# A change to a kernel

A Trainium2 kernel in Tile for eight cores. Each change is traced through the code before it is run; then its result is given, and at the end why.

## The inputs

From the reference program:

~~~python
D_MODEL = 1024
BATCH = 1
SEQ = 512
DEPTH = 1
HEAD_DIM = 64
N_Q_HEADS = 16
N_KV_HEADS = 4
GROUP = N_Q_HEADS // N_KV_HEADS
ATTN_WIDTH = N_Q_HEADS * HEAD_DIM
KV_WIDTH = N_KV_HEADS * HEAD_DIM
WINDOW = 128
BLOCK = 128
CONV_CH = D_MODEL
CONV_WIDTH = 31
D_FF = 4 * D_MODEL
N_BUCKETS = 32
MAX_DISTANCE = 128
EPS = 1e-6
NEG = -1e30
Q_END = ATTN_WIDTH
K_END = Q_END + KV_WIDTH
V_END = K_END + KV_WIDTH
GLU_END = V_END + 2 * CONV_CH
IN_WIDTH = GLU_END + 2 * D_MODEL
kernel_name = "hybrid_swa_sink_conformer_gated_block"
_drawn_inputs = setup_float32
def setup_float32(seed: int = 0) -> dict:
    key = jax.random.key(0)
    ks = jax.random.split(key, 20)
    f32 = jnp.float32
    def nrm(k, shape, scale):
        return jax.random.normal(k, shape, f32) * scale
    L = DEPTH
    return {
        "x": nrm(ks[0], (BATCH, SEQ, D_MODEL), 1.0),
        "norm_mix_g": 1.0 + nrm(ks[1], (L, D_MODEL), 0.02),
        "w_in": nrm(ks[2], (L, D_MODEL, IN_WIDTH), D_MODEL ** -0.5),
        "q_norm_g": 1.0 + nrm(ks[3], (L, HEAD_DIM), 0.02),
        "k_norm_g": 1.0 + nrm(ks[4], (L, HEAD_DIM), 0.02),
        "attn_sinks": nrm(ks[5], (L, N_Q_HEADS), 0.5),
        "rel_bias": nrm(ks[6], (N_BUCKETS, N_Q_HEADS), 0.5),
        "w_attn_o": nrm(ks[7], (L, ATTN_WIDTH, D_MODEL), ATTN_WIDTH ** -0.5),
        "w_dw": nrm(ks[8], (L, CONV_WIDTH, CONV_CH), CONV_WIDTH ** -0.5),
        "b_dw": nrm(ks[9], (L, CONV_CH), 0.02),
        "conv_ln_g": 1.0 + nrm(ks[10], (L, CONV_CH), 0.02),
        "conv_ln_b": nrm(ks[11], (L, CONV_CH), 0.02),
        "w_conv_out": nrm(ks[12], (L, CONV_CH, D_MODEL), CONV_CH ** -0.5),
        "w_out": nrm(ks[13], (L, D_MODEL, D_MODEL), D_MODEL ** -0.5),
        "norm_mlp_g": 1.0 + nrm(ks[14], (L, D_MODEL), 0.02),
        "w_ff1": nrm(ks[15], (L, D_MODEL, D_FF), D_MODEL ** -0.5),
        "w_ff2": nrm(ks[16], (L, D_FF, D_MODEL), D_FF ** -0.5),
    }
def setup_float32(seed=0):
    import zlib
    import numpy as np
    out = dict(_drawn_inputs(seed))
    spreads = {}
    factors = {'norm_mix_g': 6.096,
     'q_norm_g': 8.0,
     'k_norm_g': 8.0,
     'attn_sinks': 41.795,
     'b_dw': 14.329,
     'conv_ln_g': 29.256,
     'conv_ln_b': 28.194,
     'norm_mlp_g': 8.787}
    for name, (base, spread) in spreads.items():
        noise = np.random.default_rng([zlib.crc32(name.encode()), seed]).standard_normal(out[name].shape)
        drawn = base * np.exp(spread * noise) if base else spread * noise
        out[name] = __import__('jax').numpy.asarray(drawn.astype(out[name].dtype))
    for name, factor in factors.items():
        out[name] = (out[name] * factor).astype(out[name].dtype)
    return out
def setup_inputs():
    return {k: jnp.asarray(v).astype(jnp.bfloat16) for k, v in setup_float32(0).items()}
~~~

## The kernel

This version passes the check below. Lines that stand in the diff are not repeated here, as marked.

~~~python
import numpy as np
import ml_dtypes
import concourse.bass as bass
from concourse import mybir
from concourse.libnrt import (
    TRN2_NUM_CORES_PER_NODE,
    PhysicalAddress,
    get_dma_mask_from_physical,
    logical_to_physical_core_id,
)
BF = mybir.dt.bfloat16
F32 = mybir.dt.float32
ALU = mybir.AluOpType
ACTF = mybir.ActivationFunctionType
AX = mybir.AxisListType
NEG = -1e30
EPS = 1e-6
def input_shard_spec():
    ax = ("core_a", "core_b", "hbm")
    return {
        "attn_sinks": (None, ax),
        "rel_bias": (None, ax),
        "w_attn_o": (None, None, "hbm"),
        "w_dw": (None, None, ax),
        "b_dw": (None, ax),
        "conv_ln_g": (None, ax),
        "conv_ln_b": (None, ax),
        "w_conv_out": (None, None, "hbm"),
        "w_out": (None, "hbm", None),
        "w_ff1": (None, None, "hbm"),
        "w_ff2": (None, None, "hbm"),
    }
def _bucket(n):
    if n < 16:
        return n
    v = 16 + int(np.float32(np.log(np.float32(n) / np.float32(16))) / np.float32(np.log(8.0)) * np.float32(16))
    return min(v, 31)
def _constants():
    c = np.zeros((32, 128), np.float32)
    for i in range(128):
        c[_bucket(127 - i), i] = 1.0
    return c.astype(ml_dtypes.bfloat16)
def kernel(tc, ins, outs):
    nc = tc.nc
    out = outs[0]
    GROUPS = [list(range(8))]
    PE, V, S, G, SY = nc.tensor, nc.vector, nc.scalar, nc.gpsimd, nc.sync
# ... lines 48 to 56 stand in the diff
            return Q.tile(shape, dt, name=name, tag=tag or name)
        xs = sb("xs", [128, 4, 1024])
# ... lines 59 to 148 stand in the diff
                V.tensor_scalar(uT[:, d, :], tpd[d // 2][:, d % 2, :], g1, None, op0=ALU.mult)
# ... lines 150 to 173 stand in the diff
        rS = sb("rS", [128, 8, 8], F32)
        rX = sb("rX", [128, 8, 128])
        rM = sb("rM", [128, 16, 128])
        rF = sb("rF", [128, 4, 1024])
        with tc.collective(replica_groups=GROUPS, shared_outs=[rO[:], rH[:], rG[:], rS[:], rX[:], rM[:], rF[:]], sems=10) as cc:
            sG, sS, sH, sO, sX0, sX1, sM0, sM1, sF0, sF1 = cc.sems
            def arms():
                for arm in tc.SwitchCoreId([mybir.EngineType.Pool], n=TRN2_NUM_CORES_PER_NODE):
                    base = arm.logical - arm.logical % 8
                    r = arm.logical % 8
                    phys = lambda q: logical_to_physical_core_id(base + q, arm.node_id_4, trn_type="TRN2")
                    def send(dst_ap, src_ap, sem, q):
                        dst = phys(q)
                        pa = PhysicalAddress.from_phys(dst)
                        cc.remote_dma(dst_ap, src_ap, remote_sem=sem, pid=pa.pnc, routing_id=pa.rid,
                                      dma_engine_mask=get_dma_mask_from_physical(arm.pa.phys, dst))
                    def incs(frm, to):
                        return bin(get_dma_mask_from_physical(phys(frm), phys(to))).count("1")
                    yield r, send, incs
            a_ps = ps("a_ps", [128, 512], tag="b6")
            g_ps = ps("g_ps", [128, 512], tag="b7")
            for k in range(8):
                PE.matmul(g_ps[:], lhsT=wi[:, k, 128:256], rhs=uT[:, k, :], start=(k == 0), stop=(k == 7))
                PE.matmul(a_ps[:], lhsT=wi[:, k, 0:128], rhs=uT[:, k, :], start=(k == 0), stop=(k == 7))
# ... lines 198 to 233 stand in the diff
            es = sb("es", [128, 8], F32)
            rden = sb("rden", [128, 8], F32)
            pr = sb("pr", [128, 2, 4, 256])
            pT = sb("pT", [128, 2, 8, 128])
            sc = [[ps(f"sc{h}{i}", [128, 2, 256], tag=f"b{2 + 2 * h + i}") for i in range(2)] for h in range(2)]
            for h in range(2):
                hs = slice(h * 64, h * 64 + 64)
                for b in range(4):
                    o = sc[h][b // 2][:, b % 2, :]
                    qv = qn[hs, b * 128:(b + 1) * 128]
                    if b == 0:
                        PE.matmul(o[:, 0:128], lhsT=ident[:], rhs=negt[:], start=True, stop=True)
                        PE.matmul(o[:, 128:256], lhsT=flip[:], rhs=bias[:, h, 128:256], start=True, stop=False)
                        PE.matmul(o[:, 128:256], lhsT=qv, rhs=kn[hs, 0:128], start=False, stop=True)
# ... lines 248 to 260 stand in the diff
                V.tensor_tensor(rden[:, hb], ssum[:, hb], es[:, hb], op=ALU.add)
# ... lines 262 to 395 stand in the diff
            S.copy(xh[:], xt[:])
            ff = sb("ff", [128, 512])
            y_ps = [ps(f"y_ps{j}", [128, 256], tag=f"b{j}") for j in range(2)]
            for k in range(16):
                for j in range(2):
                    PE.matmul(y_ps[j][:], lhsT=hm[:, k, :], rhs=w2[0][:, k, j * 256:(j + 1) * 256], start=(k == 0), stop=False)
            for j in range(2):
                for k in range(16):
                    PE.matmul(y_ps[j][:], lhsT=rM[:, k, :], rhs=w2[1][:, k, j * 256:(j + 1) * 256], start=False, stop=(k == 15))
                V.scalar_tensor_tensor(ff[:, j * 256:(j + 1) * 256], y_ps[j][:], r2[:], xh[:, j * 256:(j + 1) * 256], op0=ALU.mult, op1=ALU.add)
            for r, send, incs in arms():
                for j, s in ((0, sF0), (1, sF1)):
                    c0 = (r % 2) * 512 + j * 256
                    send(rF[:, r // 2, c0:c0 + 256], ff[:, j * 256:(j + 1) * 256], s, 0)
                if r == 0:
                    for j, s in ((0, sF0), (1, sF1)):
                        cc.wait_inc(s, sum(incs(q, 0) for q in range(8)), acquire=[rF[:, :, f * 512 + j * 256:f * 512 + j * 256 + 256] for f in range(2)])
            with tc.If(pid == 0):
                ov = out[0].rearrange("(t p) c -> p t c", p=128)
                for j in range(2):
                    for f in range(2):
                        c0 = f * 512 + j * 256
                        SY.dma_start(out=ov[:, :, c0:c0 + 256], in_=rF[:, :, c0:c0 + 256])
~~~

## The check

Each version is built for the chip and then run in the instruction-level simulator with its race detector on. The run must end, and the outputs must be finite and agree with the reference within bounds. A version can fail by a data race, a semaphore race, a deadlock, NaN or inf, wrong values, a read of memory that it has not written, or a refusal by the build. The simulator fills memory that was never written with NaN and refuses most reads of bytes that still belong to an earlier tile. Tile gives a tile its slot at its first write; tiles of one tag take their slots in the order in which the code first writes them, while other ready work may be reordered; a deadlock over slots is found when the kernel is built. The race detector takes semaphore waits and drains, with what follows from them, as order. Queue order serves between TensorE's matmuls and transposes, except in the row-tile case below; on another engine it does not order a compute instruction's write after an earlier compute instruction's read, whatever the distance. It also counts as data races, when nothing orders them, two engines on one PSUM bank and 32-partition quadrant, reads included; two matmuls from different row tiles of one tiling mode into one bank and quadrant; and two Pool instructions in which different Q7 cores both read or both write the same 16 partitions, the cores being counted from each operand's start partition. A wait on an engine's compute instruction covers its earlier compute instructions. Most reads of SBUF or PSUM bytes last written under another tensor's name are refused, padding included.

## Change 1, to the kernel above

~~~diff
--- before.py
+++ after.py
@@ -48,9 +48,12 @@
     cst_d = nc.inline_tensor(_constants(), name="cst_tab")
     scr = nc.dram_tensor("bias_scr", [2, 384], BF)
     pid = nc.partition_id()
+    fv = V.snap(V.partition_id() % 2 * 4)
+    tv = G.snap(G.partition_id() // 2)
+    fg = G.snap(G.partition_id() % 2 * 4)
     SW = tc.sbuf_pool(name="sbuf", bufs=1)
     PS = tc.psum_pool(name="psum", bufs=1)
-    with SW as P, PS as Q:
+    with SW as P, PS as Q, tc.manual_schedule():
         def sb(name, shape, dt=BF, tag=None):
             return P.tile(shape, dt, name=name, tag=tag or name)
         def ps(name, shape, dt=F32, tag=None):
@@ -59,90 +62,109 @@
         st = sb("st", [52, 128])
         for t in range(4):
             (SY if t % 2 == 0 else S).dma_start(out=xs[:, t, :], in_=ins["x"][0, t * 128:(t + 1) * 128, :])
+        S.dma_start(out=st[44:52, :], in_=ins["norm_mix_g"][0].rearrange("(k p) -> k p", p=128))
+        S.dma_start(out=st[0:31, :], in_=ins["w_dw"][0])
         wi = sb("wi", [128, 8, 768])
         wv = ins["w_in"][0].rearrange("(k p) n -> p k n", p=128)
-        SY.dma_start(out=wi[:, :, 0:128], in_=wv[:, :, bass.ds(pid * 128 + 1536, 128)])
-        SY.dma_start(out=wi[:, :, 128:256], in_=wv[:, :, bass.ds(pid * 128 + 2560, 128)])
-        S.dma_start(out=st[44:52, :], in_=ins["norm_mix_g"][0].rearrange("(k p) -> k p", p=128))
-        S.dma_start(out=st[0:31, :], in_=ins["w_dw"][0])
-        G.dma_start(out=st[31:32, :], in_=ins["b_dw"][:, :])
-        G.dma_start(out=st[32:33, :], in_=ins["conv_ln_g"][:, :])
-        G.dma_start(out=st[33:34, :], in_=ins["conv_ln_b"][:, :])
-        G.dma_start(out=st[34:35, :].rearrange("p (h d) -> p h d", h=2), in_=ins["q_norm_g"][:, :].unsqueeze(1).broadcast_to([1, 2, 64]))
-        G.dma_start(out=st[35:36, :].rearrange("p (h d) -> p h d", h=2), in_=ins["k_norm_g"][:, :].unsqueeze(1).broadcast_to([1, 2, 64]))
-        S.dma_start(out=st[36:44, :], in_=ins["norm_mlp_g"][0].rearrange("(k p) -> k p", p=128))
+        kvh = pid // 2
+        for c0, w, off in ((128, 128, pid * 128 + 2560), (0, 128, pid * 128 + 1536), (256, 128, pid * 128),
+                           (384, 64, kvh * 64 + 1024), (448, 64, kvh * 64 + 1280)):
+            SY.dma_start(out=wi[:, :, c0:c0 + w], in_=wv[:, :, bass.ds(off, w)])
         cst = sb("cst", [32, 128])
-        SY.dma_start(out=cst[:], in_=cst_d[:, :])
         relb = sb("relb", [32, 2])
-        SY.dma_start(out=relb[:], in_=ins["rel_bias"][:, :])
         snk = sb("snk", [1, 2])
-        SY.dma_start(out=snk[:], in_=ins["attn_sinks"][:, :])
-        SY.dma_start(out=wi[:, :, 256:384], in_=wv[:, :, bass.ds(pid * 128, 128)])
-        kvh = pid // 2
-        SY.dma_start(out=wi[:, :, 384:448], in_=wv[:, :, bass.ds(kvh * 64 + 1024, 64)])
-        SY.dma_start(out=wi[:, :, 448:512], in_=wv[:, :, bass.ds(kvh * 64 + 1280, 64)])
-        SY.dma_start(out=wi[:, :, 512:640], in_=wv[:, :, bass.ds(pid * 128 + 3584, 128)])
-        SY.dma_start(out=wi[:, :, 640:768], in_=wv[:, :, bass.ds(pid * 128 + 4608, 128)])
-        def loadw(name, v, k, n, pieces, tag=None):
-            w = sb(name, [128, k, n], tag=tag)
-            s = k // pieces
-            for i in range(pieces):
-                SY.dma_start(out=w[:, i * s:(i + 1) * s, :], in_=v[:, i * s:(i + 1) * s, :])
-            return w
+        for c0, w, off in ((512, 128, pid * 128 + 3584), (640, 128, pid * 128 + 4608)):
+            SY.dma_start(out=wi[:, :, c0:c0 + w], in_=wv[:, :, bass.ds(off, w)])
         def rows(a):
             return a.rearrange("(k p) n -> p k n", p=128)
-        wao = loadw("wao", rows(ins["w_attn_o"][0]), 8, 512, 4)
-        wco = loadw("wco", rows(ins["w_conv_out"][0]), 8, 512, 4)
-        wou = loadw("wou", rows(ins["w_out"][0]), 4, 1024, 4)
-        w1 = loadw("w1", rows(ins["w_ff1"][0]), 8, 2048, 8)
+        wao = sb("wao", [128, 8, 512])
+        wco = sb("wco", [128, 8, 512])
+        wou = sb("wou", [128, 4, 1024])
+        w1 = sb("w1", [128, 8, 2048])
+        w2 = [sb(f"w2{j}", [128, 16, 512]) for j in range(2)]
+        for k in range(8):
+            SY.dma_start(out=wao[:, k, :], in_=rows(ins["w_attn_o"][0])[:, k, :])
+        for k in range(8):
+            SY.dma_start(out=wco[:, k, :], in_=rows(ins["w_conv_out"][0])[:, k, :])
+        for k in range(8):
+            h = slice(k % 2 * 512, k % 2 * 512 + 512)
+            SY.dma_start(out=wou[:, k // 2, h], in_=rows(ins["w_out"][0])[:, k // 2, h])
+        for c0, c1 in ((0, 768), (768, 1536), (1536, 2048)):
+            for k in range(8):
+                SY.dma_start(out=w1[:, k, c0:c1], in_=rows(ins["w_ff1"][0])[:, k, c0:c1])
         w2v = rows(ins["w_ff2"][0])
         fh = pid % 2
-        w2 = []
         for j in range(2):
-            w = sb(f"w2{j}", [128, 16, 512])
-            for i in range(8):
-                SY.dma_start(out=w[:, 2 * i:2 * i + 2, :], in_=w2v[:, bass.ds((fh if j == 0 else (1 - fh)) * 16 + 2 * i, 2), :])
-            w2.append(w)
+            i = 0
+            for n in [1, 2] * 5 + [1]:
+                SY.dma_start(out=w2[j][:, i:i + n, :], in_=w2v[:, bass.ds((fh if j == 0 else (1 - fh)) * 16 + i, n), :])
+                i += n
+        wz = sb("wz", [128, 512], tag="f0")
+        V.memset(wz[:], 0.0)
         ones = sb("ones", [128, 128])
-        ident = sb("ident", [128, 128])
-        G.memset(ones[:], 1.0)
-        G.affine_select(out=ident[:], in_=ones[:], pattern=[[-1, 128]], compare_op=ALU.is_equal, fill=0.0, base=0, channel_multiplier=1)
-        flip = sb("flip", [128, 128])
+        V.memset(ones[:], 1.0)
+        epst = sb("epst", [128, 1], F32)
+        V.memset(epst[:], EPS)
         negt = sb("negt", [128, 128])
         V.memset(negt[:], NEG)
         rv = sb("rv", [2, 384])
         V.memset(rv[:], NEG)
         hp = sb("hp", [128, 542])
         V.memset(hp[:, 0:30], 0.0)
-        nhalf = sb("nhalf", [128, 12], F32)
-        V.memset(nhalf[:], -0.5)
-        def rsqrt(o, i, n):
-            G.tensor_scalar(o, i, EPS, None, op0=ALU.add)
-            G.tensor_tensor(o, o, nhalf[:, 0:n], op=ALU.pow)
+        ident = sb("ident", [128, 128])
+        G.affine_select(out=ident[:], in_=ones[:], pattern=[[-1, 128]], compare_op=ALU.is_equal, fill=0.0, base=0, channel_multiplier=1)
+        G.dma_start(out=st[31:32, :], in_=ins["b_dw"][:, :])
+        G.dma_start(out=st[32:33, :], in_=ins["conv_ln_g"][:, :])
+        G.dma_start(out=st[33:34, :], in_=ins["conv_ln_b"][:, :])
+        G.dma_start(out=st[34:35, :].rearrange("p (h d) -> p h d", h=2), in_=ins["q_norm_g"][:, :].unsqueeze(1).broadcast_to([1, 2, 64]))
+        G.dma_start(out=st[35:36, :].rearrange("p (h d) -> p h d", h=2), in_=ins["k_norm_g"][:, :].unsqueeze(1).broadcast_to([1, 2, 64]))
+        G.dma_start(out=st[36:44, :], in_=ins["norm_mlp_g"][0].rearrange("(k p) -> k p", p=128))
+        G.dma_start(out=relb[:], in_=ins["rel_bias"][:, :])
+        G.dma_start(out=snk[:], in_=ins["attn_sinks"][:, :])
+        G.dma_start(out=cst[:], in_=cst_d[:, :])
+        flip = sb("flip", [128, 128])
+        G.affine_select(out=flip[:], in_=ones[:], pattern=[[1, 128]], compare_op=ALU.is_equal, fill=0.0, base=-127, channel_multiplier=1)
+        def warm(n, bank, src=None):
+            d = ps(f"wm{bank}{n}", [128, 512], tag=bank)
+            for _ in range(n):
+                PE.matmul(d[:], lhsT=wz[:, 0:128] if src is None else src[:, 0:128], rhs=wz[:] if src is None else src, start=True, stop=True)
+        warm(22, "b7")
+        def rsqrt(o, i, tmp, **kw):
+            S.activation(tmp, i, ACTF.Ln, bias=epst[:], **kw)
+            S.activation(o, tmp, ACTF.Exp, scale=-0.5)
         us = sb("us", [128, 4, 1024], tag="A")
         uT = sb("uT", [128, 8, 512])
         junk = sb("junk", [128, 1024], tag="px")
         junk2 = sb("junk2", [128, 1024], tag="xsq")
         ssq = sb("ssq", [128, 4], F32)
         rst = sb("rst", [128, 4], F32)
+        rtm = sb("rtm", [128, 4], F32)
         tpd = [ps(f"tpd{i}", [128, 2, 512], BF, tag=f"b{i}") for i in range(4)]
-        for t in range(4):
-            if t % 2 == 0:
-                S.activation(junk[:], xs[:, t, :], ACTF.Square, scale=1.0 / 32, accum_out=ssq[:, t:t + 1])
-            else:
-                V.scalar_tensor_tensor(junk2[:], xs[:, t, :], 1.0 / 1024, xs[:, t, :], op0=ALU.mult, op1=ALU.mult, accum_out=ssq[:, t:t + 1])
-            rsqrt(rst[:, t:t + 1], ssq[:, t:t + 1], 1)
+        def ssqa(t):
+            S.activation(junk[:], xs[:, t, :], ACTF.Square, scale=1.0 / 32, accum_out=ssq[:, t:t + 1])
+        def ssqv(t):
+            V.scalar_tensor_tensor(junk2[:], xs[:, t, :], 1.0 / 1024, xs[:, t, :], op0=ALU.mult, op1=ALU.mult, accum_out=ssq[:, t:t + 1])
+        def scale_t(t):
+            rsqrt(rst[:, t:t + 1], ssq[:, t:t + 1], rtm[:, t:t + 1])
             V.tensor_scalar(us[:, t, :], xs[:, t, :], rst[:, t:t + 1], None, op0=ALU.mult)
             for d in range(8):
                 PE.transpose(tpd[d // 2][:, d % 2, t * 128:(t + 1) * 128], us[:, t, d * 128:(d + 1) * 128], ident[:])
         cols = sb("cols", [128, 64], F32)
+        wdh = sb("wdh", [128, 32])
         cps = ps("cps", [128, 64], BF, tag="b4")
+        ssqa(0)
+        ssqv(1)
+        scale_t(0)
+        ssqa(2)
+        scale_t(1)
+        ssqv(3)
+        scale_t(2)
         PE.transpose(cps[:, 0:52], st[0:52, :], ident[0:52, 0:52])
         V.tensor_copy(cols[:, 0:52], cps[:, 0:52])
+        V.tensor_scalar(wdh[:, 0:31], cols[:, 0:31], 0.5, None, op0=ALU.mult)
+        scale_t(3)
         V.tensor_scalar(cols[:, 32:34], cols[:, 32:34], 0.5, None, op0=ALU.mult)
         V.tensor_scalar(cols[:, 34:35], cols[:, 34:35], 0.125, None, op0=ALU.mult)
-        wdh = sb("wdh", [128, 32])
-        V.tensor_scalar(wdh[:, 0:31], cols[:, 0:31], 0.5, None, op0=ALU.mult)
         for d in range(8):
             g1 = cols[:, 44 + d:45 + d]
             if d % 2 == 0:
@@ -150,24 +172,10 @@
             else:
                 S.activation(uT[:, d, :], tpd[d // 2][:, d % 2, :], ACTF.Copy, scale=g1)
         dg = sb("dg", [128, 31, 128])
-        for a, b in ((0, 8), (8, 31)):
+        def diag(a, b):
             G.affine_select(out=dg[:, a:b, :], in_=wdh[:, a:b].unsqueeze(2).broadcast_to([128, b - a, 128]), pattern=[[0, b - a], [-1, 128]],
                             compare_op=ALU.is_equal, fill=0.0, base=0, channel_multiplier=1)
-        rb_ps = ps("rb_ps", [128, 512], tag="b5")
-        PE.matmul(rb_ps[0:2, 0:128], lhsT=relb[:], rhs=cst[:], start=True, stop=True)
-        PE.matmul(rb_ps[:, 128:130], lhsT=ones[0:1, :], rhs=snk[:], start=True, stop=True)
-        V.tensor_copy(rv[:, 128:256], rb_ps[0:2, 0:128])
-        snkb = sb("snkb", [128, 2], F32)
-        V.tensor_copy(snkb[:], rb_ps[:, 128:130])
-        S.dma_start(out=scr[:, :], in_=rv[:])
-        bias = sb("bias", [128, 2, 256])
-        for h in range(2):
-            src = bass.AP(tensor=scr, offset=h * 384, ap=[[1, 128], [1, 256]])
-            S.dma_start(out=bias[:, h, :], in_=src)
-        G.affine_select(out=flip[:], in_=ones[:], pattern=[[1, 128]], compare_op=ALU.is_equal, fill=0.0, base=-127, channel_multiplier=1)
-        xo = sb("xo", [128, 1, 1024])
-        tv = G.snap(G.partition_id() // 2)
-        G.tensor_copy(xo[:], xs[:, bass.ds(tv, 1), :])
+        diag(0, 12)
         rO = sb("rO", [128, 8, 128])
         rH = sb("rH", [128, 8, 128])
         rG = sb("rG", [128, 8, 256])
@@ -198,36 +206,53 @@
             tg = sb("tg", [128, 512], F32, tag="f0")
             S.activation(tg[:], g_ps[:], ACTF.Tanh, scale=0.5)
             V.scalar_tensor_tensor(hp[:, 30:542], tg[:], 1.0, a_ps[:], op0=ALU.add, op1=ALU.mult)
+            rb_ps = ps("rb_ps", [128, 512], tag="b5")
+            PE.matmul(rb_ps[0:2, 0:128], lhsT=relb[:], rhs=cst[:], start=True, stop=True)
+            PE.matmul(rb_ps[:, 128:130], lhsT=ones[0:1, :], rhs=snk[:], start=True, stop=True)
+            V.tensor_copy(rv[:, 128:256], rb_ps[0:2, 0:128])
+            snkb = sb("snkb", [128, 2], F32)
+            V.tensor_copy(snkb[:], rb_ps[:, 128:130])
+            G.dma_start(out=scr[:, :], in_=rv[:])
+            diag(12, 31)
+            bias = sb("bias", [128, 2, 256])
+            for h in range(2):
+                src = bass.AP(tensor=scr, offset=h * 384, ap=[[1, 128], [1, 256]])
+                G.dma_start(out=bias[:, h, :], in_=src)
             qkv = [ps(f"qkv{i}", [128, 2, 256], tag=f"b{4 + i}") for i in range(2)]
-            for b in range(4):
-                for k in range(8):
-                    PE.matmul(qkv[b // 2][:, b % 2, :], lhsT=uT[:, k, b * 128:(b + 1) * 128], rhs=wi[:, k, 256:512], start=(k == 0), stop=(k == 7))
             qss = sb("qss", [128, 4, 3], F32)
             rq = sb("rq", [128, 4, 3], F32)
             qkn = sb("qkn", [128, 4, 4, 64])
             vv = sb("vv", [128, 4, 64])
+            for b in range(4):
+                for k in range(8):
+                    PE.matmul(qkv[b // 2][:, b % 2, :], lhsT=uT[:, k, b * 128:(b + 1) * 128], rhs=wi[:, k, 256:512], start=(k == 0), stop=(k == 7))
             for i in range(2):
                 bs = slice(2 * i, 2 * i + 2)
                 sq = sb(f"sq{i}", [128, 2, 3, 64], F32, tag=f"f{1 + i}")
                 pv = qkv[i][:, :, 0:192].rearrange("p b (h d) -> p b h d", d=64)
                 S.activation(sq[:], pv, ACTF.Square, scale=0.125)
                 V.tensor_reduce(qss[:, bs, :], sq[:], axis=AX.X, op=ALU.add)
-                rsqrt(rq[:, bs, :].rearrange("p b h -> p (b h)"), qss[:, bs, :].rearrange("p b h -> p (b h)"), 6)
-                V.tensor_tensor(qkn[:, bs, 0:3, :], pv, rq[:, bs, :].unsqueeze(3).broadcast_to([128, 2, 3, 64]), op=ALU.mult)
-                G.tensor_copy(qkn[:, bs, 3, :], qkn[:, bs, 2, :])
-                S.copy(vv[:, bs, :], qkv[i][:, :, 192:256])
+                rqv = rq[:, bs, :].rearrange("p b h -> p (b h)")
+                rsqrt(rqv, qss[:, bs, :].rearrange("p b h -> p (b h)"), rqv)
+                V.tensor_tensor(qkn[:, bs, 0:2, :], pv[:, :, 0:2, :], rq[:, bs, 0:2].unsqueeze(3).broadcast_to([128, 2, 2, 64]), op=ALU.mult)
+                V.tensor_tensor(qkn[:, bs, 2:4, :], pv[:, :, 2:3, :].broadcast_to([128, 2, 2, 64]), rq[:, bs, 2:3].unsqueeze(3).broadcast_to([128, 2, 2, 64]), op=ALU.mult)
+            for i in range(2):
+                S.copy(vv[:, 2 * i:2 * i + 2, :], qkv[i][:, :, 192:256])
+            c_ps = ps("c_ps", [128, 512], tag="b7")
+            def taps(a, b):
+                for j in range(a, b):
+                    PE.matmul(c_ps[:], lhsT=dg[:, j, :], rhs=hp[:, j:j + 512], start=(j == 0), stop=(j == 30))
             qT = ps("qT", [128, 512], BF, tag="b0")
             kT = ps("kT", [128, 512], BF, tag="b1")
+            qn = sb("qn", [128, 512])
+            kn = sb("kn", [128, 512])
+            taps(0, 8)
             for b in range(4):
                 PE.transpose(qT[:, b * 128:(b + 1) * 128], qkn[:, b, 0:2, :].rearrange("p h d -> p (h d)"), ident[:])
                 PE.transpose(kT[:, b * 128:(b + 1) * 128], qkn[:, b, 2:4, :].rearrange("p h d -> p (h d)"), ident[:])
-            qn = sb("qn", [128, 512])
-            kn = sb("kn", [128, 512])
             S.activation(qn[:], qT[:], ACTF.Copy, scale=cols[:, 34:35])
             V.tensor_scalar(kn[:], kT[:], cols[:, 35:36], None, op0=ALU.mult)
-            c_ps = ps("c_ps", [128, 512], tag="b7")
-            for j in range(16):
-                PE.matmul(c_ps[:], lhsT=dg[:, j, :], rhs=hp[:, j:j + 512], start=(j == 0), stop=False)
+            taps(8, 12)
             mx = sb("mx", [128, 8], F32)
             ngm = sb("ngm", [128, 8], F32)
             ssum = sb("ssum", [128, 8], F32)
@@ -248,13 +273,14 @@
                     else:
                         PE.matmul(o[:, :], lhsT=flip[:], rhs=bias[:, h, :], start=True, stop=False)
                         PE.matmul(o[:, :], lhsT=qv, rhs=kn[hs, (b - 1) * 128:(b + 1) * 128], start=False, stop=True)
-            for j in range(16, 31):
-                PE.matmul(c_ps[:], lhsT=dg[:, j, :], rhs=hp[:, j:j + 512], start=False, stop=(j == 30))
+            taps(12, 31)
             for h in range(2):
                 hb = slice(4 * h, 4 * h + 4)
                 for i in range(2):
                     V.tensor_reduce(mx[:, 4 * h + 2 * i:4 * h + 2 * i + 2], sc[h][i][:], axis=AX.X, op=ALU.max)
                 V.tensor_scalar(ngm[:, hb], mx[:, hb], snkb[:, h:h + 1], -1.0, op0=ALU.max, op1=ALU.mult)
+            for h in range(2):
+                hb = slice(4 * h, 4 * h + 4)
                 S.activation(es[:, hb], ngm[:, hb], ACTF.Exp, bias=snkb[:, h:h + 1])
                 for b in range(4):
                     S.activation(pr[:, h, b, :], sc[h][b // 2][:, b % 2, :], ACTF.Exp, bias=ngm[:, 4 * h + b:4 * h + b + 1], accum_out=ssum[:, 4 * h + b:4 * h + b + 1])
@@ -262,134 +288,161 @@
                 V.reciprocal(rden[:, hb], rden[:, hb])
                 for b in range(4):
                     V.tensor_scalar(pr[:, h, b, :], pr[:, h, b, :], rden[:, 4 * h + b:4 * h + b + 1], None, op0=ALU.mult)
+            xo = sb("xo", [128, 1, 1024])
+            G.tensor_copy(xo[:], xs[:, bass.ds(tv, 1), :])
+            tq = []
+            for h in range(2):
+                tp2 = ps(f"tq{h}", [128, 8, 128], BF, tag=f"b{h}")
+                for b in range(4):
+                    for i in range(2):
+                        if b == 0 and i == 0:
+                            continue
+                        PE.transpose(tp2[:, 2 * b + i, :], pr[:, h, b, i * 128:(i + 1) * 128], ident[:])
+                tq.append(tp2)
             cb = sb("cb", [128, 512])
             csq = sb("csq", [128, 512])
             S.activation(cb[:], c_ps[:], ACTF.Identity, bias=cols[:, 31:32])
             S.activation(csq[:], c_ps[:], ACTF.Square, bias=cols[:, 31:32])
+            for h in range(2):
+                V.tensor_copy(pT[:, h, 1:8, :], tq[h][:, 1:8, :])
+            g2 = [ps(f"g2_ps{i}", [128, 512], tag=f"b{2 + i}") for i in range(2)]
+            def gate(i, k0, k1):
+                for k in range(k0, k1):
+                    PE.matmul(g2[i][:], lhsT=wi[:, k, 512 + 128 * i:640 + 128 * i], rhs=uT[:, k, :], start=(k == 0), stop=(k == 7))
+            gate(0, 0, 4)
             s_ps = ps("s_ps", [128, 4, 2], tag="b6")
-            for b in range(4):
-                PE.matmul(s_ps[:, b, 0:1], lhsT=cb[:, b * 128:(b + 1) * 128], rhs=ones[:, 0:1], start=True, stop=True)
-                PE.matmul(s_ps[:, b, 1:2], lhsT=csq[:, b * 128:(b + 1) * 128], rhs=ones[:, 0:1], start=True, stop=True)
+            for i, t in ((0, cb), (1, csq)):
+                for b in range(4):
+                    PE.matmul(s_ps[:, b, i:i + 1], lhsT=t[:, b * 128:(b + 1) * 128], rhs=ones[:, 0:1], start=True, stop=True)
             sst = sb("sst", [128, 8], F32)
             V.tensor_scalar(sst[:], s_ps[:].rearrange("p b s -> p (b s)"), 1.0 / 1024, None, op0=ALU.mult)
             nS = cc.remote_dma_broadcast_einops(rS[:], sst[:], remote_sem=sS, repeat="R p f -> S p R f")
-            o_ps = ps("o_ps", [128, 512], tag="b1")
-            for h in range(2):
-                tp2 = ps(f"tq{h}", [128, 8, 128], BF, tag="b0")
-                for b in range(4):
-                    for i in range(2):
-                        if b == 0 and i == 0:
-                            continue
-                        PE.transpose(tp2[:, 2 * b + i, :], pr[:, h, b, i * 128:(i + 1) * 128], ident[:])
-                V.tensor_copy(pT[:, h, 1:4, :], tp2[:, 1:4, :])
-                S.copy(pT[:, h, 4:8, :], tp2[:, 4:8, :])
+            cc.wait_inc(sS, nS, acquire=[rS[:]])
+            o_ps = ps("o_ps", [128, 512], tag="b4")
+            for h in range(2):
                 for b in range(4):
                     idx = [(2 * b + i, b - 1 + i) for i in range(2) if not (b == 0 and i == 0)]
                     for n, (sl, kb) in enumerate(idx):
                         PE.matmul(o_ps[h * 64:(h + 1) * 64, b * 128:(b + 1) * 128], lhsT=vv[:, kb, :], rhs=pT[:, h, sl, :], start=(n == 0), stop=(n == len(idx) - 1))
             oT = sb("oT", [128, 4, 2, 128])
-            V.tensor_copy(oT[:, :, 0, :], o_ps[:].rearrange("p (t f) -> p t f", t=4))
-            S.copy(oT[:, :, 1, :], o_ps[:].rearrange("p (t f) -> p t f", t=4))
+            o4 = o_ps[:].rearrange("p (t f) -> p t f", t=4)
+            S.copy(oT[:, :, 1, :], o4)
+            V.tensor_copy(oT[:, :, 0, :], o4)
             nO = cc.remote_dma_broadcast_einops(rO[:], oT[:].rearrange("p t d f -> p (t d) f"), remote_sem=sO, rearrange="R p S f -> S p R f")
-            sg = sb("sg", [128, 4, 2, 256])
-            for i in range(2):
-                g2_ps = ps(f"g2_ps{i}", [128, 512], tag=f"b{2 + i}")
-                for k in range(8):
-                    PE.matmul(g2_ps[:], lhsT=wi[:, k, 512 + 128 * i:640 + 128 * i], rhs=uT[:, k, :], start=(k == 0), stop=(k == 7))
-                S.activation(sg[:, :, 0, i * 128:(i + 1) * 128], g2_ps[:].rearrange("p (t f) -> p t f", t=4), ACTF.Tanh, scale=0.5)
-                V.tensor_copy(sg[:, :, 1, i * 128:(i + 1) * 128], sg[:, :, 0, i * 128:(i + 1) * 128])
-            cc.wait_inc(sS, nS, acquire=[rS[:]])
+            cc.wait_inc(sO, nO, acquire=[rO[:]])
+            gate(0, 4, 8)
+            gate(1, 0, 8)
             tot = sb("tot", [128, 4, 2], F32)
             V.tensor_reduce(tot[:].rearrange("p b s -> p (b s)"), rS[:].rearrange("p r f -> p f r"), axis=AX.X, op=ALU.add)
             va = sb("va", [128, 4], F32)
-            AB = sb("AB", [128, 2, 4], F32)
+            AB = sb("AB", [128, 2, 4])
             V.tensor_tensor(va[:], tot[:, :, 0], tot[:, :, 0], op=ALU.mult)
             V.tensor_tensor(va[:], tot[:, :, 1], va[:], op=ALU.subtract)
-            V.tensor_scalar(va[:], va[:], 0.0, EPS, op0=ALU.max, op1=ALU.add)
-            G.tensor_tensor(AB[:, 0, :], va[:], nhalf[:, 0:4], op=ALU.pow)
+            V.tensor_scalar(va[:], va[:], 0.0, None, op0=ALU.max)
+            rsqrt(AB[:, 0, :], va[:], va[:])
             V.scalar_tensor_tensor(AB[:, 1, :], tot[:, :, 0], -1.0, AB[:, 0, :], op0=ALU.mult, op1=ALU.mult)
             dab = sb("dab", [128, 2, 4, 128])
             ab_ps = []
             for i in range(2):
                 V.tensor_tensor(dab[:, i, :, :], ident[:].unsqueeze(1).broadcast_to([128, 4, 128]), AB[:, i, :].unsqueeze(2).broadcast_to([128, 4, 128]), op=ALU.mult)
-                p = ps(f"ab_ps{i}", [128, 512], tag=f"b{4 + i}")
+                p = ps(f"ab_ps{i}", [128, 512], tag=f"b{(5, 7)[i]}")
                 PE.matmul(p[:], lhsT=ones[:], rhs=dab[:, i, :, :].rearrange("p b f -> p (b f)"), start=True, stop=True)
                 ab_ps.append(p)
+            sg = sb("sg", [128, 4, 2, 256])
+            for i in range(2):
+                S.activation(sg[:, :, 0, i * 128:(i + 1) * 128], g2[i][:].rearrange("p (t f) -> p t f", t=4), ACTF.Tanh, scale=0.5)
             xc = sb("xc", [128, 512], F32, tag="f0")
             xd = sb("xd", [128, 512], F32, tag="f1")
+            zz = sb("zz", [128, 512], F32, tag="f2")
+            th = sb("th", [128, 512], F32, tag="f3")
+            hT = sb("hT", [128, 4, 2, 128])
             V.tensor_tensor(xc[:], cb[:], ab_ps[0][:], op=ALU.mult)
             V.tensor_tensor(xd[:], xc[:], ab_ps[1][:], op=ALU.add)
-            zz = sb("zz", [128, 512], F32, tag="f2")
-            th = sb("th", [128, 512], F32, tag="f3")
             S.activation(th[:], xd[:], ACTF.Tanh, scale=cols[:, 32:33], bias=cols[:, 33:34])
             V.tensor_scalar(zz[:], xd[:], cols[:, 32:33], cols[:, 33:34], op0=ALU.mult, op1=ALU.add)
-            hT = sb("hT", [128, 4, 2, 128])
             V.scalar_tensor_tensor(hT[:, :, 0, :], th[:].rearrange("p (t f) -> p t f", t=4), 1.0, zz[:].rearrange("p (t f) -> p t f", t=4), op0=ALU.add, op1=ALU.mult)
             V.tensor_copy(hT[:, :, 1, :], hT[:, :, 0, :])
+            V.tensor_copy(sg[:, :, 1, :], sg[:, :, 0, :])
             nH = cc.remote_dma_broadcast_einops(rH[:], hT[:].rearrange("p t d f -> p (t d) f"), remote_sem=sH, rearrange="R p S f -> S p R f")
             nG = cc.remote_dma_broadcast_einops(rG[:], sg[:].rearrange("p t d f -> p (t d) f"), remote_sem=sG, rearrange="R p S f -> S p R f")
-            cc.wait_inc(sO, nO, acquire=[rO[:]])
             cc.wait_inc(sH, nH, acquire=[rH[:]])
             cc.wait_inc(sG, nG, acquire=[rG[:]])
             co_ps = ps("co_ps", [128, 4, 128], tag="b6")
-            ao_ps = ps("ao_ps", [128, 4, 128], tag="b7")
-            for w, r, p in ((wao, rO, ao_ps), (wco, rH, co_ps)):
+            ao_ps = ps("ao_ps", [128, 4, 128], tag="b4")
+            xp = [ps(f"xp{i}", [128, 4, 128], tag=f"b{i}") for i in range(2)]
+            def colproj(w, r, p):
                 for c in range(4):
                     for k in range(8):
                         PE.matmul(p[:, c, :], lhsT=w[:, k, c * 128:(c + 1) * 128], rhs=r[:, k, :], start=(k == 0), stop=(k == 7))
-            fv = V.snap(V.partition_id() % 2 * 4)
-            m1 = sb("m1", [128, 4, 128], F32, tag="f0")
-            m2 = sb("m2", [128, 4, 128], F32, tag="f1")
-            mg = sb("mg", [128, 4, 128])
+            def wo(i, m, cs, last=False):
+                for d in range(4 * i, 4 * i + 4):
+                    for c in cs:
+                        PE.matmul(xp[i][:, d % 4, :], lhsT=wou[:, c, d * 128:(d + 1) * 128], rhs=m[:, c, :], start=False, stop=last and d % 4 == 3 and c == cs[-1])
+            colproj(wao, rO, ao_ps)
+            for d in range(8):
+                PE.matmul(xp[d // 4][:, d % 4, :], lhsT=xo[:, 0, d * 128:(d + 1) * 128], rhs=ident[:], start=(d % 4 == 0), stop=False)
+            warm(8, "b2")
+            colproj(wco, rH, co_ps)
+            m1 = sb("m1", [128, 4, 128])
+            m2 = sb("m2", [128, 4, 128])
             V.scalar_tensor_tensor(m1[:], rG[:, bass.ds(fv, 4), 0:128], 1.0, ao_ps[:], op0=ALU.add, op1=ALU.mult)
             V.scalar_tensor_tensor(m2[:], rG[:, bass.ds(fv, 4), 128:256], 1.0, co_ps[:], op0=ALU.add, op1=ALU.mult)
-            V.tensor_tensor(mg[:], m1[:], m2[:], op=ALU.add)
-            xp = [ps(f"xp{i}", [128, 4, 128], tag=f"b{i}") for i in range(2)]
-            for d in range(8):
-                o = xp[d // 4][:, d % 4, :]
-                PE.matmul(o, lhsT=xo[:, 0, d * 128:(d + 1) * 128], rhs=ident[:], start=True, stop=False)
-                for c in range(4):
-                    PE.matmul(o, lhsT=wou[:, c, d * 128:(d + 1) * 128], rhs=mg[:, c, :], start=False, stop=(c == 3))
+            wo(0, m1, (0, 1, 2, 3))
+            wo(1, m1, (0, 1, 2, 3))
+            wo(0, m2, (0, 1, 2, 3), True)
+            wo(1, m2, (0, 1, 2, 3), True)
             px = sb("px", [128, 8, 128], tag="px")
-            V.tensor_scalar(px[:, 0:4, :], xp[0][:], 0.5, None, op0=ALU.mult)
-            S.activation(px[:, 4:8, :], xp[1][:], ACTF.Copy, scale=0.5)
+            for i in range(2):
+                V.tensor_scalar(px[:, 4 * i:4 * i + 2, :], xp[i][:, 0:2, :], 0.5, None, op0=ALU.mult)
+                S.activation(px[:, 4 * i + 2:4 * i + 4, :], xp[i][:, 2:4, :], ACTF.Copy, scale=0.5)
             for r, send, incs in arms():
                 send(rX[:, 0:4, :], px[:, 0:4, :], sX0, r ^ 1)
                 send(rX[:, 4:8, :], px[:, 4:8, :], sX1, r ^ 1)
                 cc.wait_inc(sX0, incs(r ^ 1, r), acquire=[rX[:, 0:4, :]])
                 cc.wait_inc(sX1, incs(r ^ 1, r), acquire=[rX[:, 4:8, :]])
+            warm(5, "b2")
             x2 = sb("x2", [128, 8, 128])
             ug = sb("ug", [128, 8, 128], tag="pT")
             for i in range(2):
                 V.tensor_tensor(x2[:, 4 * i:4 * i + 4, :], px[:, 4 * i:4 * i + 4, :], rX[:, 4 * i:4 * i + 4, :], op=ALU.add)
-                for d in range(4 * i, 4 * i + 4):
+                for d in (0, 1, 3):
+                    d += 4 * i
                     V.tensor_scalar(ug[:, d, :], x2[:, d, :], cols[:, 36 + d:37 + d], None, op0=ALU.mult)
+                d = 4 * i + 2
+                S.activation(ug[:, d, :], x2[:, d, :], ACTF.Copy, scale=cols[:, 36 + d:37 + d])
+            xsq = sb("xsq", [128, 8, 128], tag="xsq")
+            xw = sb("xw", [128, 4, 128])
+            S.activation(xsq[:], x2[:], ACTF.Square)
             hm = sb("hm", [128, 16, 128], tag="pr")
+            fp = [ps(f"f_ps{i}", [128, 4, 128], tag=f"b{(3, 5, 7, 6)[i]}") for i in range(4)]
+            def ff1(i, ks, cs=range(4)):
+                for c in cs:
+                    for k in ks:
+                        PE.matmul(fp[i][:, c, :], lhsT=w1[:, k, (4 * i + c) * 128:(4 * i + c + 1) * 128], rhs=ug[:, k, :],
+                                  start=(k == 0 and c == 0), stop=(k == 7 and c == 3))
+            rl = [sb(f"rl{i}", [128, 4, 128], F32, tag=f"f{i % 2}") for i in range(4)]
+            ff1(0, range(0, 4))
+            ff1(1, range(0, 4))
+            ff1(0, range(4, 8))
+            ff1(1, range(4, 8))
+            for i in range(2, 4):
+                ff1(i, range(8))
             for i in range(4):
-                f_ps = ps(f"f_ps{i}", [128, 4, 128], tag=f"b{2 + i}")
-                for c in range(4):
-                    for k in range(8):
-                        PE.matmul(f_ps[:, c, :], lhsT=w1[:, k, (4 * i + c) * 128:(4 * i + c + 1) * 128], rhs=ug[:, k, :], start=(k == 0), stop=(k == 7))
-                rl = sb(f"rl{i}", [128, 4, 128], F32, tag=f"f{i % 2}")
-                S.activation(rl[:], f_ps[:], ACTF.Relu)
-                V.tensor_tensor(hm[:, 4 * i:4 * i + 4, :], rl[:], rl[:], op=ALU.mult)
+                S.activation(rl[i][:], fp[i][:], ACTF.Relu)
+                V.tensor_tensor(hm[:, 4 * i:4 * i + 4, :], rl[i][:], rl[i][:], op=ALU.mult)
+            G.tensor_copy(xw[:], x2[:, bass.ds(fg, 4), :])
             for r, send, incs in arms():
                 send(rM[:, 0:8, :], hm[:, 0:8, :], sM0, r ^ 1)
                 send(rM[:, 8:16, :], hm[:, 8:16, :], sM1, r ^ 1)
                 cc.wait_inc(sM0, incs(r ^ 1, r), acquire=[rM[:, 0:8, :]])
                 cc.wait_inc(sM1, incs(r ^ 1, r), acquire=[rM[:, 8:16, :]])
-            xsq = sb("xsq", [128, 8, 128], tag="xsq")
-            xw = sb("xw", [128, 4, 128])
-            fg = G.snap(G.partition_id() % 2 * 4)
-            G.tensor_copy(xw[:], x2[:, bass.ds(fg, 4), :])
-            S.activation(xsq[:], x2[:], ACTF.Square)
-            q_s = ps("q_s", [128, 1], tag="b6")
+            q_s = ps("q_s", [128, 1], tag="b4")
             for d in range(8):
                 PE.matmul(q_s[:], lhsT=xsq[:, d, :], rhs=ones[:, 0:1], start=(d == 0), stop=(d == 7))
             r2 = sb("r2", [128, 1], F32)
             V.tensor_scalar(r2[:], q_s[:], 1.0 / 1024, EPS, op0=ALU.mult, op1=ALU.add)
             V.reciprocal(r2[:], r2[:])
-            xt = ps("xt", [128, 512], BF, tag="b7")
+            xt = ps("xt", [128, 512], BF, tag="b2")
             for d in range(4):
                 PE.transpose(xt[:, d * 128:(d + 1) * 128], xw[:, d, :], ident[:])
             xh = sb("xh", [128, 512])
~~~

### Trace

1. The diff, hunk by hunk.
 - Hunk 1: `fv`, `tv`, `fg` are snapped early; `tc.manual_schedule()` is entered.
 - Hunk 2: loads are reordered over SY, S and G. `wz` [128,512] bf16 is added under tag `f0`. `warm(n, bank, src=None)` is added. `rsqrt` becomes Ln and Exp on S with `epst`. The RMS steps are staggered and the diagonals split by `diag`.
 - Hunk 3: only `diag(0, 12)` stays early; the bias build and `xo` move out.
 - Hunk 4: `rb_ps` (b5), `scr`, `bias` and `diag(12, 31)` move after `tg` (tag `f0`). The copied key comes from a broadcast; `taps` covers 31 matmuls in b7.
 - Hunk 5: `taps(12, 31)`; the softmax loop is split.
 - Hunk 6: `tq0/1` (b0, b1), `g2` (b2, b3), `s_ps` (b6), `o_ps` (b4) and `ab_ps` (b5, b7); waits on sS and sO come earlier. `AB` turns bf16. `xp` (b0, b1) accumulates `xo`, `m1`, `m2`. `warm(8, "b2")` and `warm(5, "b2")` are added. `ff1` uses b3, b5, b7, b6; `q_s` is in b4 and `xt` in b2.

2. Weight pieces. `[1, 2] * 5 + [1]` sums to 15 + 1 = 16, so `w2[j]` is filled at i = 0, 1, 3, ..., 13, 15. `w1` columns run 0–768, 768–1536 and 1536–2048 for k = 0..7. `wou` takes k // 2 = 0..3 with both halves. The `wi` pieces cover 128–256, 0–128, 256–384, 384–448, 448–512, 512–640 and 640–768. Nothing is left unwritten.

3. `rsqrt`. `S.activation(tmp, i, ACTF.Ln, bias=epst[:], **kw)` computes ln(ssq + EPS), then Exp with scale -0.5 gives the inverse root. `epst` is memset beforehand. For `AB`, `va` is clamped at 0 before EPS is added, so Ln gets a positive argument. Storing `AB` in bf16 rounds each factor by at most about 0.4 percent, and `dab` was bf16 already. No NaN arises here.

4. `scr`. Can the reads of the bias strip run ahead of its write? Both are DMAs on G, and the Trainium skill states that two DMAs on one queue are not ordered, so queue order alone gives nothing. The dependency goes through the DRAM tensor: `G.dma_start(out=scr[:, :], in_=rv[:])` and the AP with `tensor=scr` name the same handle, so the access tracking supplies the wait. The last read offset is 384 + 127 + 255 = 766, below 768.

5. Warm-up operands and tag `f0`. The pool is `tc.sbuf_pool(name="sbuf", bufs=1)`, so one tag has one slot. The lines are:
 - `wz = sb("wz", [128, 512], tag="f0")`, then `V.memset(wz[:], 0.0)`: `wz` takes the slot.
 - `warm(22, "b7")`: 22 matmuls read `wz`.
 - `tg = sb("tg", [128, 512], F32, tag="f0")`, then `S.activation(tg[:], g_ps[:], ACTF.Tanh, scale=0.5)`: `tg` wants the slot at this write.
 - `xc = sb("xc", [128, 512], F32, tag="f0")`: the third owner.
 - `warm(8, "b2")` after `colproj(wao, rO, ao_ps)` and the `xo` matmuls.
 - `warm(5, "b2")` after the rX exchange.
 Do the late calls read `wz`? Neither passes `src`, so the body evaluates `lhsT=wz[:, 0:128] if src is None` and `rhs=wz[:] if src is None`. Both read `wz`, 8 and 5 times.

6. Can the slot be free at `tg`? A tile's release depends on all of its accessors. The last accessor of `wz` is the fifth matmul of `warm(5, "b2")`. So the first write of `tg` needs that matmul to have been done. What does that matmul need? In the TensorE order it follows `colproj(wco, rH, co_ps)`, which reads `rH`. This core's share of `rH` is sent from `hT`, built from `xd`, hence from `cb`, from `c_ps`, whose taps read `hp`. `hp[:, 30:542]` is written by `V.scalar_tensor_tensor(hp[:, 30:542], tg[:], 1.0, a_ps[:], ...)`. That reads `tg`. The circle is `tg` → release of `wz` → `warm(5)` → `rH`/`co_ps` → `hp` → `tg`.

7. Could reordering open the circle, with the warm matmuls moved up? The destination `wmb28` has tag b2. First writes within a tag follow code order, so it must come after `tpd2`, `sc00` and `g2_ps0` in b2. `sc00` needs `bias`, `qn` and `kn`, none of which needs `tg`. However, `g2_ps0` is released by the tanh into `sg`, which need not read `tg` either, so bank tags alone would not close it. The order that `manual_schedule` keeps does: on PE, `taps(0, 8)` stands before all of `sc`, and the taps read `hp`. On S, the write of `tg` also stands before the `sq`, `qn` and `pr` activations that feed `sc`. Under code order the circle holds on every run.

8. Could `tg` overwrite the slot anyway, with `wz` then read stale? That would be a read of bytes under another tensor's name. Slot allocation waits for a release that depends on every accessor, so the allocator stops at `tg` before that read is reached.

9. Remaining banks. `xp`: start only for d = 0 and d = 4 clears b0 and b1; the other `xo` matmuls find their bits clear and overwrite, as the Trainium skill's PSUM page describes; `wo` then adds. `ff1`: start only at c = 0, k = 0; columns c = 1..3 overwrite at k = 0 and add through k = 7, also when `ff1(0, ...)` and `ff1(1, ...)` alternate between b3 and b5. `tq`: slot 0 is skipped and the copy takes 1:8. These close.

10. Other shared tags and the early waits. `junk2` on `xsq`, `junk` on `px`, `pT` under `ug` and `pr` under `hm` are each read for the last time before the successor's first write in code order. `rl0` and `rl2` share `f0`, and the square on V frees the slot between them. Every core issues its sS broadcast before its own sS wait, and likewise for sO, so no cross-core circle appears.

11. Weighing. One fault stands: `wz` shares the single `f0` slot with `tg` and `xc`, while two later warm-up calls still read it. The circle depends neither on timing nor on data and is met during slot allocation. A stale read of `wz` is the lesser possibility, should the slot be handed over early. The forecast is a deadlock over the `f0` slot, found by the build.

Verdict before the run: it deadlocks (chance of passing: 4 in 100).

### Result

The version deadlocked.

~~~text
concourse.bass_interp.DeadlockException: Deadlock detected!
Tile tg_363 (needed by I-364, InstActivation from kernel.py::207) is waiting for a slot of tag 'f0' of pool 'sbuf' (bufs=1); all of that tag's slots are held by wz_210.
Tile qkv1_378 (needed by I-399, InstMatmult from kernel.py::228) is waiting for a slot of tag 'b5' of pool 'psum' (bufs=1); all of that tag's slots are held by rb_ps_366.
If the tiles on a line above must be live at the same time, raise bufs= for their tag or give some of them another tag.
Core 0, ins I-365, InstTensorScalarPtr from kernel.py::208 deadlocked waiting for instruction I-364, InstActivation from kernel.py::207 to complete in instruction I-365
Core 0, ins I-369, InstTensorCopy from kernel.py::212 deadlocked waiting for instruction I-365, InstTensorScalarPtr from kernel.py::208 to start in instruction I-369
Core 0, ins I-371, InstTensorCopy from kernel.py::214 deadlocked waiting for instruction I-369, InstTensorCopy from kernel.py::212 to start in instruction I-371
Core 0, ins I-372, InstDMACopy from kernel.py::215 deadlocked waiting for instruction I-369, InstTensorCopy from kernel.py::212 to complete in instruction I-372
Core 0, ins I-373, InstTensorScalarAffineSelect from kernel.py::176 deadlocked waiting for instruction I-372, InstDMACopy from kernel.py::215 to start in instruction I-373
Core 0, ins I-375, InstDMACopy from kernel.py::220 deadlocked waiting for instruction I-372, InstDMACopy from kernel.py::215 to complete in instruction I-375
Core 0, ins I-375, InstDMACopy from kernel.py::220 deadlocked waiting for instruction I-373, InstTensorScalarAffineSelect from kernel.py::176 to start in instruction I-375
Core 0, ins I-376, InstDMACopy from kernel.py::220 deadlocked waiting for instruction I-372, InstDMACopy from kernel.py::215 to complete in instruction I-376
Core 0, ins I-376, InstDMACopy from kernel.py::220 deadlocked waiting for instruction I-375, InstDMACopy from kernel.py::220 to start in instruction I-376
[cut]
~~~

## Trying a fix

Steps 5 and 6 found it: tg_363 (I-364) waits for slot f0, held by wz_210 until warm(5, "b2"). The qkv1_378 wait on rb_ps_366 in b5 follows from I-365 and I-369. The slot must outlive that warm-up; tag ff is next needed after it.

~~~diff
--- before.py
+++ after.py
@@ -100,5 +100,5 @@
                 SY.dma_start(out=w2[j][:, i:i + n, :], in_=w2v[:, bass.ds((fh if j == 0 else (1 - fh)) * 16 + i, n), :])
                 i += n
-        wz = sb("wz", [128, 512], tag="f0")
+        wz = sb("wz", [128, 512], tag="ff")
         V.memset(wz[:], 0.0)
         ones = sb("ones", [128, 128])
~~~

With f0 free, tg can be written. The tiles wz and ff are both 1024 bytes per partition, so SBUF does not grow, and ff is first written after the last warm matmul. Walking tags b0 to b7 and f0 to f3 in code order shows no second circle. Remaining risks are values never yet run: AB, m1 and m2 in bf16, and the single-start accumulation in xp and fp. These weigh modestly against a pass. Chance of passing: 83 in 100.

The patched version passed the check.

The run confirms that the `f0` wait was what stopped the build and that no further fault that the check finds was hidden behind it; the patched version was not run on a chip. The patch cures the fault and keeps all three warm-up calls. It adds no ordering of note, since `ff` is written after the last warm matmul in any case. Leaving out `tag="f0"` would be another place to mend, at 1024 bytes per partition more.

## Why change 1 failed

With `bufs=1` a tag has one slot, and a tile keeps it until every accessor has run; `manual_schedule` keeps the late accessors where the code puts them. So a tag may be shared only if the next tile's first write is not needed by any use of the tile before it. Before the change, `f0` went from `tg` to `xc` to `m1`, each with its last use before the next one's first write.

On a chip. The build stops while the instructions are being ordered, so no program exists and nothing reaches a chip.

The trace in hindsight. The forecast was right. Steps 5 to 7 decided it: they listed the late reads of `wz` and followed them back to `tg`.

Step 10 is false in one place: "`junk2` on `xsq`, `junk` on `px`, ... are each read for the last time". No printed line reads `junk` or `junk2`; both are only written, as the main output of an operation whose `accum_out` is used. The conclusion there is unaffected. Step 7 is false where it says that the `pr` activations feed `sc`: they read `sc`. Its circle stands on `taps(0, 8)`, `sq` and `qn`. Step 1 places `diag` in hunk 2, but it stands in hunk 3.

The recounts hold: the `w2` pieces sum to 16, the last strip offset is 766, and the late matmuls number 13. The message settles the doubt of step 8: the build stops at `tg`, and no stale read occurs. The patched version leaves the lines of steps 9 and 10 unchanged and passes.

To carry over. When a helper with a default operand is called again later in a manually ordered kernel, list all its calls before giving that operand a shared `bufs=1` tag. Check that the tag's next tile is not needed, directly or through other engines, by any of them.
